# A change to a kernel

A Trainium2 kernel in Tile. Each change is traced through the code before it is run; then its result is given, and at the end why.

## The inputs

From the reference program:

~~~python
D_MODEL = 1024
BATCH = 1
SEQ = 256
DEPTH = 2
N_MIXERS = 2
N_ATTN_LAYERS = (DEPTH + 1) // 2
N_CONV_LAYERS = DEPTH // 2
RMS_EPS = 1e-6
HEAD_DIM = 64
N_Q_HEADS = D_MODEL // HEAD_DIM
N_KV_HEADS = 4
GROUP = N_Q_HEADS // N_KV_HEADS
WINDOW = 128
ROT_DIM = HEAD_DIM // 4
ROPE_THETA = 500000.0
QKV_DIM = (N_Q_HEADS + 2 * N_KV_HEADS) * HEAD_DIM
NEG_INF = -1e30
CONV_WIDTH = 3
PEER_HEADS = 8
N_KEYS = 128
N_EXPERTS = N_KEYS * N_KEYS
PEER_TOPK = 16
QUERY_DIM = 256
QUERY_HALF = QUERY_DIM // 2
TOKEN_BLOCK = 128
DEPTH_2 = 1
A_HEADS = 8
A_HEAD_DIM = 64
A_WIDTH = A_HEADS * A_HEAD_DIM
MOBA_BLOCK = 256
MOBA_TOPK = 3
MOBA_Q_CHUNK = 32
B_HEADS = 8
B_NOPE = 64
B_ROPE = 32
B_V = 64
B_WIDTH = B_HEADS * B_V
Q_LORA = 256
KV_LORA = 128
MLA_Q_BLOCK = 128
PEER_NKEYS = 128
PEER_EXPERTS = PEER_NKEYS * PEER_NKEYS
PEER_HALF = 128
PEER_QDIM = 2 * PEER_HALF
PEER_TOKEN_CHUNK = 128
ROPE_THETA_2 = 10000.0
IN_TOTAL = 3 * A_WIDTH + Q_LORA + KV_LORA + B_ROPE + 2 * D_MODEL
def setup_inputs(seed=0):
    out = dict(first_inputs(seed))
    for name, value in second_inputs(seed + 1).items():
        if name != "x":
            out[name + "_2"] = value
    return out
def setup_inputs(seed=0):
    import zlib
    import numpy as np
    out = dict(_drawn_inputs(seed))
    spreads = {}
    factors = {'norm_ffn': 3.209,
     'attn_q_norm': 3.907,
     'attn_k_norm': 3.449,
     'attn_sinks': 3.59,
     'mix_norm_g_2': 8.0,
     'q_norm_g_2': 8.0,
     'kv_norm_g_2': 8.0,
     'ffn_norm_g_2': 44.783,
     'final_norm_g_2': 7.45}
    for name, (base, spread) in spreads.items():
        noise = np.random.default_rng([zlib.crc32(name.encode()), seed]).standard_normal(out[name].shape)
        drawn = base * np.exp(spread * noise) if base else spread * noise
        out[name] = __import__('jax').numpy.asarray(drawn.astype(out[name].dtype))
    for name, factor in factors.items():
        out[name] = (out[name] * factor).astype(out[name].dtype)
    return out
~~~

## The kernel

This version passes the check below. Parts that the changes do not touch are left out, as marked.

~~~python
import itertools
import math
from contextlib import ExitStack
import numpy as np
import concourse.bass as bass
import concourse.tile as tile
from concourse import mybir
from concourse._compat import with_exitstack
F32 = mybir.dt.float32
F32R = mybir.dt.float32r
F16 = mybir.dt.float16
B16 = mybir.dt.bfloat16
I32 = mybir.dt.int32
U32 = mybir.dt.uint32
AF = mybir.ActivationFunctionType
ALU = mybir.AluOpType
AX = mybir.AxisListType
P = 128
S = 256
NTB = 2
D = 1024
KT = D // P
EPS = 1e-6
NEG = -1e30
CH = 1024
BIG = 4096
NH0, NKV0, HD = 16, 4, 64
ROT = 16
PH = 8
TOPK = 16
NKEY = 128
NQ = 8
JQ = NKEY // NQ
GSC = 2.0 ** 15
CONSTS = [("ident", P), ("cos0", NTB * ROT // 2), ("sin0", NTB * ROT // 2),
# ... lines 36 to 39 left out
OFF = {}
# ... lines 41 to 44 left out
NCONST = _o
TWO_PI_PARTS = []
# ... lines 47 to 53 left out
class Side:
    def __init__(self, k):
        self.k = k
        self.q = []
        self.debt = 0.0
    def add(self, cost, fn, search=False):
        self.q.append((cost, fn, search))
    def searching(self):
        return all(s for _, _, s in self.q[:2])
    def pump(self, budget):
        self.debt += budget
        with self.k.tc.issue_after(self.k.behind):
            while self.q and self.debt > 0:
                c, fn, _ = self.q.pop(0)
                fn()
                self.debt -= c
        if not self.q:
            self.debt = min(self.debt, 0.0)
    def spread(self, n):
        self.pump(sum(c for c, _, _ in self.q) / n)
    def flush(self):
        for _, fn, _ in self.q:
            fn()
        self.q = []
        self.debt = 0.0
class K:
    def __init__(self, ctx, tc):
        self.tc, self.nc = tc, tc.nc
        nc = self.nc
        pool = lambda name, bufs, **kw: ctx.enter_context(tc.tile_pool(name=name, bufs=bufs, **kw))
        self.one = pool("one", 1)
        self.raw = pool("raw", 5)
        self.spl = pool("spl", 5)
        self.quad = pool("quad", 1)
        self.big = pool("big", 3)
        self.w = pool("w", 2)
        self.sm = pool("sm", 24)
        self.ps_y = pool("ps_y", 4, space=bass.MemoryType.PSUM)
        self.ps_a = pool("ps_a", 2, space=bass.MemoryType.PSUM)
        self.ps_g = pool("ps_g", 2, space=bass.MemoryType.PSUM)
        self.n = 0
        self.behind = None
    def name(self, s):
        self.n += 1
        return f"{s}_{self.n}"
    def psy(self):
        return self.ps_y.tile([P, 512], F32, tag="y", name=self.name("psy"))
    def psa(self):
        return self.ps_a.tile([P, 512], F32, tag="a", name=self.name("psa"))
    def psg(self):
        return self.ps_g.tile([P, 512], F32, tag="g", name=self.name("psg"))
    def bigt(self, dt=F32):
        return self.big.tile([P, BIG], dt, tag="big", name=self.name("big"))
    def quadt(self):
        t = self.quad.tile([P, 4, BIG], F32, tag="quad", name=self.name("quad"))
        return [t[:, n] for n in range(4)], t
    def new_ring(self):
        self.ring, self.at = self.bigt(), 0
    def tmp(self):
        self.at = (self.at + 1) % 7
        return self.ring[:, self.at * 512:(self.at + 1) * 512]
    def bigr(self):
        t = self.bigt(F32R).rearrange("p (i k t) -> p i k t", i=2, t=S)
        return t[:, 0], t[:, 1]
    def wt(self):
        return self.w.tile([P, 512], F32, tag="wf", name=self.name("w"))
    def small(self, n, dt=F32):
        return self.sm.tile([P, 16], dt, tag="small", name=self.name("small"))[:, :n]
    def setup(self, consts, x, stage):
        nc = self.nc
        self.c = self.one.tile([P, NCONST], F32, tag="c", name="consts")
        a = OFF["g_mix0"][0] + 6 * KT
        nc.sync.dma_start(self.c[:, :a], consts[:, :a])
        self.ident = self.cv("ident")
        self.x = self.one.tile([P, NTB, D], F32, tag="x", name="x_sb")
        self.junk = self.one.tile([P, 512], F16, tag="junk", name="junk")
        self.ones = self.one.tile([P, P], F32, tag="ones", name="ones")
# ... lines 131 to 139 left out
            for n in range(2):
                self.norm_part(4 * n, 4)
        self.iota = self.one.tile([P, NKEY, 2], F16, tag="iota", name="iota")
        self.iota16 = self.one.tile([P, 16, 16], F16, tag="iota16", name="iota16")
    def masks_tile(self):
        self.masks = self.one.tile([P, 5 * P], B16, tag="masks", name="masks")
    def iotas(self, iot, masks):
        nc = self.nc
        for a, b in ((0, 512), (512, 640)):
            t = self.wt()
            nc.sync.dma_start(t[:, :b - a], masks[:, a:b])
            nc.vector.tensor_copy(self.masks[:, a:b], t[:, :b - a])
        t = self.wt()
        nc.sync.dma_start(t, iot)
        nc.vector.tensor_copy(self.iota.rearrange("p a b -> p (a b)"), t[:, :256])
        nc.vector.tensor_copy(self.iota16.rearrange("p a b -> p (a b)"), t[:, 256:])
    def cv(self, name):
        a, b = OFF[name]
        return self.c[:, a:b]
    def stream(self, src, n=CH, pool_l=False):
        nc = self.nc
        raw = self.raw.tile([P, CH], F32, tag="raw", name=self.name("raw"))[:, :n]
        nc.sync.dma_start(raw, src)
        h = self.spl.tile([P, CH], F32R, tag="h", name=self.name("h"))[:, :n]
        l = self.spl.tile([P, CH], F32R, tag="l", name=self.name("l"))[:, :n]
        nc.scalar.activation(h, raw, AF.Copy)
        eng = nc.gpsimd if pool_l else nc.vector
        ins = eng.tensor_sub(l, raw, h.bitcast(F32))
        if not pool_l:
            self.behind = ins.ins
        return h, l
    def new_squares(self):
        self.ss = self.small(2 * 4).rearrange("p (b n) -> p b n", b=NTB)
        self.nsq = 0
    def square(self, tb, n, xs):
        self.nsq = max(self.nsq, n + 1)
        self.nc.scalar.activation(self.junk[:, :xs.shape[-1]], xs, AF.Square,
                                  accum_out=self.ss[:, tb, n:n + 1])
    def squares(self):
        for n in range(2):
            for tb in range(NTB):
                self.square(tb, n, self.x[:, tb, n * 512:(n + 1) * 512])
    def rsqrt(self, v, n):
# ... lines 183 to 188 left out
        for _ in range(3):
# ... lines 190 to 199 left out
        return y
    def rstd(self, ss, width):
        ms = self.small(ss.shape[-1])
        self.nc.vector.tensor_scalar(ms, ss, 1.0 / width, EPS, op0=ALU.mult, op1=ALU.add)
        return self.rsqrt(ms, ss.shape[-1])
    def x_rstd(self):
        nc = self.nc
        ss = self.small(NTB)
        if self.nsq == 2:
            nc.vector.tensor_add(ss[:, :, None], self.ss[:, :, 0:1], self.ss[:, :, 1:2])
        else:
            nc.vector.tensor_reduce(ss, self.ss, axis=AX.X, op=ALU.add)
        return self.rstd(ss, D)
    def rms_scale(self, src, xn, width):
        nc = self.nc
        ss = self.small(NTB)
        nc.scalar.activation(xn[:, 0], src[:, 0], AF.Square, accum_out=ss[:, 0:1])
        nc.vector.scalar_tensor_tensor(xn[:, 1], src[:, 1], 1.0, src[:, 1], op0=ALU.mult,
                                       op1=ALU.mult, accum_out=ss[:, 1:2])
        r = self.rstd(ss, width)
        nc.scalar.activation(xn[:, 0], src[:, 0], AF.Identity, scale=r[:, 0:1])
        nc.vector.tensor_scalar_mul(xn[:, 1], src[:, 1], r[:, 1:2])
    def transpose_split(self, src, gain, kt, h, l, bank=None):
        nc = self.nc
        for k0 in range(0, kt, 2):
            nk = min(2, kt - k0)
            ps = (bank or self.psg)()
            p3 = ps.rearrange("p (k t) -> p k t", k=2)
            for k in range(nk):
                for tb in range(NTB):
                    o, a = p3[:, k, tb * P:(tb + 1) * P], src[:, tb, (k0 + k) * P:(k0 + k + 1) * P]
                    nc.tensor.transpose(o, a, self.ident)
            if gain is None:
                nc.scalar.activation(h[:, k0:k0 + nk], p3[:, :nk], AF.Copy)
                nc.vector.tensor_sub(l[:, k0:k0 + nk], p3[:, :nk], h[:, k0:k0 + nk].bitcast(F32))
            else:
                for k in range(nk):
                    g = gain[:, k0 + k:k0 + k + 1]
                    nc.scalar.activation(h[:, k0 + k], p3[:, k], AF.Identity, scale=g)
                    nc.vector.scalar_tensor_tensor(l[:, k0 + k], p3[:, k], g,
                                                   h[:, k0 + k].bitcast(F32),
                                                   op0=ALU.mult, op1=ALU.subtract)
    def hT_tiles(self):
        self.hT2 = self.one.tile([P, 2, KT, S], F32R, tag="hT", name=self.name("hT"))
        return self.hT2[:, 0], self.hT2[:, 1]
    GAINS = {"m0": "g_mix0", "p0": "g_ffn0", "m1": "g_mix1", "p1": "g_ffn1", "m2": "g_mix2",
             "p2": "g_ffn2"}
    def open_norm(self, stage):
        self.nt = None
        self.new_squares()
        if stage in self.GAINS:
            hl = self.bigr() if stage[0] == "p" else self.hT_tiles()
            self.nt = (self.cv(self.GAINS[stage]),) + tuple(hl)
    def norm_part(self, k0, nk, bank=None):
        if self.nt:
            g, h, l = self.nt
            self.transpose_split(self.x[:, :, k0 * P:(k0 + nk) * P], g[:, k0:k0 + nk], nk,
                                 h[:, k0:k0 + nk], l[:, k0:k0 + nk], bank)
    def normed(self):
        return self.nt[1:], self.x_rstd()
    def row(self, r, out):
        nc = self.nc
        t = self.wt()
        ps = self.psg()
        for tb in range(NTB):
            d = t[:, tb * P:(tb + 1) * P]
            nc.vector.tensor_scalar_mul(d, self.ident, r[:, tb:tb + 1])
            nc.tensor.matmul(ps[:, tb * P:(tb + 1) * P], self.ones, d, start=True, stop=True)
        nc.scalar.activation(out, ps[:, :S], AF.Copy)
    def p1(self, hT, W, n0, ps, tb, ks=None, first=True, last=True, outer=False):
        nc = self.nc
        hh, hl = hT
        ks = range(len(W)) if ks is None else ks
        parts = ((hh, 0), (hh, 1), (hl, 0))
        if outer:
            seq = [(x, part, k) for x, part in parts for k in ks]
        else:
            seq = [(x, part, k) for k in ks for x, part in parts]
        for n, (x, part, k) in enumerate(seq):
            nc.tensor.matmul(ps, x[:, k, tb * P:(tb + 1) * P], W[k][part][:, n0:n0 + 256],
                             start=first and n == 0, stop=last and n == len(seq) - 1)
    def p2(self, hT, W, n0, ps):
        nc = self.nc
        hh, hl = hT
        kt = len(W)
        for k, (wh, wl) in enumerate(W):
            a, b = wh[:, n0:n0 + P], wl[:, n0:n0 + P]
            nc.tensor.matmul(ps, a, hh[:, k, :], start=k == 0, stop=False)
            nc.tensor.matmul(ps, a, hl[:, k, :], start=False, stop=False)
            nc.tensor.matmul(ps, b, hh[:, k, :], start=False, stop=k == kt - 1)
    def load(self, parts, w, pool_l=False):
        out = []
        for src in parts:
            n = src.shape[-1]
            h, l = self.stream(src, n, pool_l)
            out += [(h[:, i:i + w], l[:, i:i + w]) for i in range(0, n, w)]
        return out
    def proj1(self, hT, src, pool_l=(False, False), outer=False):
        W = self.load([src[0]], 256, pool_l[0]) + self.load([src[1]], 256, pool_l[1])
        p3 = self.psa().rearrange("p (b n) -> p b n", b=NTB)
        for tb in range(NTB):
            self.p1(hT, W, 0, p3[:, tb], tb, outer=outer)
        return p3
    def proj2(self, hT, src, c, pool_l=(False, False)):
        p3 = self.psa().rearrange("p (k t) -> p k t", k=2)
        for n in range(2):
            self.p2(hT, self.load([src[2 * c + n]], P, pool_l[n]), 0, p3[:, n])
        return p3
    def out_early(self, yT, w, c, kt, bank):
        W = []
        for n in range((kt + 3) // 4):
            W += self.load([w[c][n]], 256)
        ps = [bank()[:, :256] for _ in range(NTB)]
        for tb in range(NTB):
            self.p1(yT, W, 0, ps[tb], tb, range(kt), True, False)
        return W, ps, kt
    def out_more(self, yT, w, c, e, kt):
        W, ps, k0 = e
        for n in range(len(W) // 4, (kt + 3) // 4):
            W += self.load([w[c][n]], 256)
        for tb in range(NTB):
            self.p1(yT, W, 0, ps[tb], tb, range(k0, kt), False, False)
        return W, ps, kt
    def add_out(self, yT, w, nxt, scale=None, early=()):
        nc = self.nc
        self.open_norm(nxt)
        for c in range(D // 256):
            if c < len(early):
                W, ps, kt = early[c]
                for n in range(len(W) // 4, 2):
                    W += self.load([w[c][n]], 256)
                for tb in range(NTB):
                    self.p1(yT, W, 0, ps[tb], tb, range(kt, KT), False, True)
            else:
                p3 = self.proj1(yT, w[c])
                ps = [p3[:, tb] for tb in range(NTB)]
            xs = self.x[:, :, c * 256:(c + 1) * 256]
            for tb in range(NTB):
                if scale is None:
                    nc.vector.tensor_add(xs[:, tb], ps[tb], xs[:, tb])
                else:
                    nc.vector.scalar_tensor_tensor(xs[:, tb], ps[tb], scale[:, tb:tb + 1],
                                                   xs[:, tb], op0=ALU.mult, op1=ALU.add)
            self.norm_part(2 * c, 2)
            for tb in range(NTB):
                self.square(tb, c, xs[:, tb])
    def rope(self, dst, src, cos, sin, half, nh):
# ... lines 347 to 353 left out
        sb = sin[:, :, None, :].to_broadcast([P, NTB, nh, half])
# ... lines 355 to 360 left out
        nc.vector.tensor_add(dst[:, :, :, half:2 * half], dst[:, :, :, half:2 * half], uv)
    def attn_pair(self, qT, kT, v, s, scale, sink, y):
        nc = self.nc
        s3 = s.rearrange("p (h n) -> p h n", h=2)
        scs = []
        for i in range(2):
            sc = self.psy()
            nc.tensor.matmul(sc[:, 0:P], qT[i][:, 0:P], kT[i][:, 0:P], start=True, stop=True)
            nc.tensor.matmul(sc[:, P:3 * P], qT[i][:, P:S], kT[i], start=True, stop=True)
            scs.append(sc)
        for i in range(2):
            for a, b, sc, mk in scale(i):
                nc.vector.scalar_tensor_tensor(s3[:, i, a:b], scs[i][:, a:b], sc, mk,
                                               op0=ALU.mult, op1=ALU.add)
        m = self.small(4).rearrange("p (b h) -> p b h", b=NTB)
        nc.vector.tensor_reduce(m[:, 0], s3[:, :, 0:P], axis=AX.X, op=ALU.max)
        nc.vector.tensor_reduce(m[:, 1], s3[:, :, P:3 * P], axis=AX.X, op=ALU.max)
        if sink is not None:
            sb = sink[:, None, :].to_broadcast([P, NTB, 2])
            nc.vector.tensor_max(m, m, sb)
        nm = self.small(4).rearrange("p (b h) -> p b h", b=NTB)
        nc.vector.tensor_scalar_mul(nm, m, -1.0)
        den = self.small(4).rearrange("p (b h) -> p b h", b=NTB)
        for i in range(2):
            nc.scalar.activation(s3[:, i, 0:P], s3[:, i, 0:P], AF.Exp, bias=nm[:, 0, i:i + 1],
                                 accum_out=den[:, 0, i:i + 1])
            nc.scalar.activation(s3[:, i, P:3 * P], s3[:, i, P:3 * P], AF.Exp,
                                 bias=nm[:, 1, i:i + 1], accum_out=den[:, 1, i:i + 1])
        e = None
        if sink is not None:
            e = self.small(4).rearrange("p (b h) -> p b h", b=NTB)
            nc.vector.tensor_add(e, nm, sb)
            nc.scalar.activation(e, e, AF.Exp)
        return lambda: self.attn_out(s3, v, den, e, y)
    def attn_out(self, s3, v, den, e, y):
        nc = self.nc
        if e is not None:
            nc.vector.tensor_add(den, den, e)
        rd = self.small(4).rearrange("p (b h) -> p b h", b=NTB)
        nc.vector.reciprocal(rd, den)
        pTs = []
        for i in range(2):
            pt = self.psy()
            for n in range(3):
                nc.tensor.transpose(pt[:, n * P:(n + 1) * P], s3[:, i, n * P:(n + 1) * P],
                                    self.ident)
            pT = self.tmp()
            nc.scalar.activation(pT[:, :3 * P], pt[:, :3 * P], AF.Copy)
            pTs.append(pT)
        pv = self.psg()[:, :4 * HD].rearrange("p (b h d) -> p b h d", b=NTB, h=2)
        for i in range(2):
            pT = pTs[i]
            nc.tensor.matmul(pv[:, 0, i], pT[:, 0:P], v[i](0), start=True, stop=True)
            nc.tensor.matmul(pv[:, 1, i], pT[:, P:2 * P], v[i](0), start=True, stop=False)
            nc.tensor.matmul(pv[:, 1, i], pT[:, 2 * P:3 * P], v[i](1), start=False, stop=True)
        nc.vector.tensor_mul(y, pv, rd[:, :, :, None].to_broadcast([P, NTB, 2, HD]))
    def mix0(self, w_qkv, w_o, nxt, tables):
        nc = self.nc
        b0, b1, b2, b3 = self.quadt()[0]
        yh, yl = self.bigr()
        self.new_ring()
        hT = self.nt[1:]
        W4 = []
        for n in range(2):
            for k in (2 * n, 2 * n + 1):
                self.norm_part(2 * k, 2, (self.psg, self.psa)[k % 2])
            W4 += self.load([w_qkv[4][n]], 256)
        self.squares()
        rx = self.x_rstd()
        self.masks_tile()
        own, band = self.masks[:, 2 * P:3 * P], self.masks[:, :2 * P]
        qkv = b0[:, :NTB * 1536].rearrange("p (b n) -> p b n", b=NTB)
        rq = b0[:, 3072:3072 + 32].rearrange("p (c b h) -> p c b h", c=4, b=NTB)
        qT = b1[:, :2048].rearrange("p (h t) -> p h t", t=S)
        kT = b1[:, 2048:3072].rearrange("p (h t) -> p h t", t=S)
        kd = b1[:, 3072:4096].rearrange("p (b g r d) -> p b g r d", b=NTB, g=4, r=2)
        ss = [b2[:, i * 768:(i + 1) * 768] for i in range(5)]
        y = b3[:, :2048].rearrange("p (b n) -> p b n", b=NTB)
        cos = self.cv("cos0").rearrange("p (b d) -> p b d", b=NTB)
        sin = self.cv("sin0").rearrange("p (b d) -> p b d", b=NTB)
        def head_norm(c, gain, p3):
            v = qkv[:, :, c * 256:(c + 1) * 256]
            v4 = v.rearrange("p b (h d) -> p b h d", d=HD)
            sq = self.tmp()
            for tb in range(NTB):
                s = sq[:, tb * 256:(tb + 1) * 256]
                nc.scalar.activation(s, p3[tb], AF.Square, scale=rx[:, tb:tb + 1])
                nc.vector.scalar_tensor_tensor(v4[:, tb], p3[tb].rearrange("p (h d) -> p h d", d=HD),
                                               rx[:, tb:tb + 1],
                                               gain[:, None, :].to_broadcast([P, 4, HD]),
                                               op0=ALU.mult, op1=ALU.mult)
            self.rope(v4, v4, cos, sin, ROT // 2, 4)
            ms = self.small(8)
            nc.vector.tensor_reduce(ms, sq.rearrange("p (g d) -> p g d", d=HD), axis=AX.X,
                                    op=ALU.add)
            r = self.rstd(ms, HD).rearrange("p (b h) -> p b h", b=NTB)
            return v4, r
        def attn(hp):
            g = hp // 2
            qs = [qT[i * HD:(i + 1) * HD, hp, :] for i in range(2)]
            ks = [kT[i * HD:(i + 1) * HD, g, :] for i in range(2)]
            vf = lambda kb: qkv[:, kb, 1280 + g * HD:1280 + (g + 1) * HD]
            r = lambda tb, i: rq[:, g, tb, (2 * hp + i) % 4:(2 * hp + i) % 4 + 1]
            return self.attn_pair(qs, ks, [vf, vf], ss[hp % 5],
                           lambda i: [(0, P, r(0, i), own), (P, 3 * P, r(1, i), band)],
                           self.cv("sink")[:, 2 * hp:2 * hp + 2],
                           y[:, :, hp * P:(hp + 1) * P].rearrange("p b (h d) -> p b h d", h=2))
        def outs(p):
            hp, fn = p
            fn()
            if hp % 2:
                k = slice(hp - 1, hp + 1)
                self.transpose_split(y[:, :, (hp - 1) * P:(hp + 1) * P], None, 2, yh[:, k], yl[:, k])
        def norm(c, p3):
            if c == 4:
                v4, r = head_norm(c, self.cv("kg"), p3)
                rb = r[:, :, :, None].to_broadcast([P, NTB, 4, HD])
                nc.vector.tensor_mul(kd[:, :, :, 0, :], v4, rb)
                nc.scalar.activation(kd[:, :, :, 1, :], kd[:, :, :, 0, :], AF.Copy)
            elif c == 5:
                for tb in range(NTB):
                    nc.scalar.activation(qkv[:, tb, c * 256:(c + 1) * 256], p3[tb],
                                         AF.Identity, scale=rx[:, tb:tb + 1])
            else:
                _, r = head_norm(c, self.cv("qg"), p3)
                nc.vector.tensor_scalar_mul(rq[:, c], r, 1.0 / math.sqrt(HD))
        def turn(c):
            if c == 5:
                return
            for i in range(2 if c == 4 else 1):
                ps = self.psg()
                p3 = ps.rearrange("p (g t) -> p g t", g=2)
                for g in range(2):
                    for tb in range(NTB):
                        if c == 4:
                            src = kd[:, tb, 2 * i + g].rearrange("p r d -> p (r d)")
                        else:
                            a = c * 256 + g * P
                            src = qkv[:, tb, a:a + P]
                        nc.tensor.transpose(p3[:, g, tb * P:(tb + 1) * P], src, self.ident)
                dst = kT[:, 2 * i:2 * i + 2] if c == 4 else qT[:, 2 * c:2 * c + 2]
                nc.scalar.activation(dst, p3, AF.Copy)
        pend, prev = [], None
        for c in (4, 0, 5, 1, 2, 3, None):
            if c == 4:
                p3 = [self.psy()[:, :256] for _ in range(NTB)]
                seq = [(x, part, tb, k) for kk in (range(4), range(4, KT))
                       for x, part in ((hT[0], 0), (hT[1], 0), (hT[0], 1))
                       for tb in range(NTB) for k in kk]
                for x, part, tb, k in seq:
                    nc.tensor.matmul(p3[tb], x[:, k, tb * P:(tb + 1) * P], W4[k][part],
                                     start=x is hT[0] and part == 0 and k == 0,
                                     stop=part == 1 and k == KT - 1)
            elif c is not None:
                p3 = self.proj1(hT, w_qkv[c], (False, False), True)
                if c == 0:
                    tables()
                p3 = [p3[:, tb] for tb in range(NTB)]
            if c is not None:
                norm(c, p3)
            if prev is not None:
                turn(prev)
            if prev not in (None, 4, 5):
                for hp in (2 * prev, 2 * prev + 1):
                    pend.append((hp, attn(hp)))
                    if len(pend) > 2:
                        outs(pend.pop(0))
            prev = c
            if c == 3:
                early = [self.out_early((yh, yl), w_o, 0, 4, self.psa)]
        early = [self.out_more((yh, yl), w_o, 0, early[0], 6),
                 self.out_early((yh, yl), w_o, 1, 4, self.psy)]
        for p in pend:
            outs(p)
        self.add_out((yh, yl), w_o, nxt, None, early)
    def mix1(self, w_in, w_out, nxt):
        nc = self.nc
        b0, b1 = self.quadt()[0][:2]
        yh, yl = self.bigr()
        hT, rx = self.normed()
        r2 = b0[:, :S]
        self.row(rx, r2)
        nc.vector.tensor_mul(r2, r2, r2)
        zz = b1[:, :KT * (S + 2)].rearrange("p (k t) -> p k t", k=KT)
        cs = [b0[:, 2048 + i * 512:2560 + i * 512].rearrange("p (k t) -> p k t", k=2)
              for i in range(2)]
        ts = [b0[:, 3072 + i * S:3072 + (i + 1) * S] for i in range(4)]
        cw = self.cv("convw").rearrange("p (j k) -> p j k", j=3)
        nc.vector.memset(zz[:, :, 0:2], 0.0)
        for i in range(4):
            pc = self.proj2(hT, w_in, 4 + i)
            nc.vector.tensor_mul(cs[i % 2], pc, r2[:, None, :].to_broadcast([P, 2, S]))
            pu = self.proj2(hT, w_in, 8 + i)
            nc.vector.tensor_mul(zz[:, 2 * i:2 * i + 2, 2:], pu, cs[i % 2])
            tt = []
            for n in range(2):
                k = 2 * i + n
                t = ts[(2 * i + n) % 4]
                nc.vector.tensor_scalar_mul(t, zz[:, k, 0:S], cw[:, 0, k:k + 1])
                nc.vector.scalar_tensor_tensor(t, zz[:, k, 1:S + 1], cw[:, 1, k:k + 1], t,
                                               op0=ALU.mult, op1=ALU.add)
                nc.vector.scalar_tensor_tensor(t, zz[:, k, 2:S + 2], cw[:, 2, k:k + 1], t,
                                               op0=ALU.mult, op1=ALU.add)
                tt.append(t)
            pb = self.proj2(hT, w_in, i)
            for n in range(2):
                k = 2 * i + n
                nc.vector.tensor_mul(tt[n], pb[:, n], tt[n])
                nc.scalar.activation(yh[:, k], tt[n], AF.Copy)
                nc.vector.tensor_sub(yl[:, k], tt[n], yh[:, k].bitcast(F32))
        self.add_out((yh, yl), w_out, nxt, rx)
    def rope_tables(self, pos_d):
        tab = self.one.tile([P, 2, NTB, 48], F32, tag="tab", name="ropetab")
        self.tab = tab
        return [(2.0, lambda: self.rope_angles(pos_d, tab)), (5.0, lambda: None),
                (0.1, lambda: self.rope_sines(tab))]
    def rope_angles(self, pos_d, tab):
# ... lines 578 to 584 left out
        ang, q, r = t[:, :n], t[:, n:2 * n], t[:, 2 * n:3 * n]
        fr = self.cv("freq")
        for tb in range(NTB):
            nc.vector.tensor_scalar_mul(ang[:, tb * 48:(tb + 1) * 48], fr, pf[:, tb:tb + 1])
# ... lines 589 to 594 left out
        c, s = (tab[:, i].rearrange("p b d -> p (b d)") for i in range(2))
        nc.vector.tensor_scalar(s, r, 3.1415925, -3.1415925, op0=ALU.min, op1=ALU.max)
        nc.vector.scalar_tensor_tensor(c, s, -1.0, s, op0=ALU.mult, op1=ALU.max)
        nc.vector.tensor_scalar(c, c, -1.0, 0.5 * math.pi, op0=ALU.mult, op1=ALU.add)
    def rope_sines(self, tab):
        t = tab.rearrange("p i b d -> p (i b d)")
        self.nc.scalar.activation(t, t, AF.Sin)
    def mix2(self, w_in, w_gate, w_qup, w_kvup, w_ba, w_bb, w_out, nxt):
        nc = self.nc
        mask = self.masks[:, 2 * P:]
        (b0, b1, b2, b3), _ = self.quadt()
        b4 = self.bigt()
        rr = self.bigt(F32R)
        self.new_ring()
        tab = self.tab
        cosA, sinA = tab[:, 0, :, 0:32], tab[:, 1, :, 0:32]
# ... lines 611 to 616 left out
        yah, yal, ybh, ybl = (r3(rr[:, i * 1024:(i + 1) * 1024]) for i in range(4))
        hT, rx = self.normed()
        rrow = self.ring[:, 3584:3840]
        self.row(rx, rrow)
# ... lines 621 to 623 left out
        ss = [b2[:, 2048 + i * 768:2816 + i * 768] for i in range(2)]
# ... lines 625 to 628 left out
        def pj(c):
            p3 = self.proj1(hT, w_in[c])
            for tb in range(NTB):
                nc.scalar.activation(proj[:, tb, c * 256:(c + 1) * 256], p3[:, tb], AF.Identity,
                                     scale=rx[:, tb:tb + 1])
        def up(W, hTn, n, dst):
            for n0 in range(0, n, 256):
                p3 = self.psa().rearrange("p (b n) -> p b n", b=NTB)
                for tb in range(NTB):
                    self.p1(hTn, W, n0, p3[:, tb], tb)
                nc.scalar.activation(dst[:, :, n0:n0 + 256], p3, AF.Copy)
# ... lines 640 to 658 left out
        for hp in range(4):
# ... lines 660 to 674 left out
        def gate(c):
            p3 = self.proj2(hT, w_gate, c)
            nc.vector.tensor_mul(p3, p3, rrow[:, None, :].to_broadcast([P, 2, S]))
            g = ga if c < 4 else gb
            k = 2 * (c % 4)
            nc.scalar.activation(g[:, k:k + 2], p3, AF.Tanh, scale=0.5)
        pend = []
        for hp in range(4):
# ... lines 683 to 699 left out
        for hp in range(4):
# ... lines 701 to 732 left out
    def peer(self, w_q, keys_d, u_d, v_d, nxt, extra=None):
# ... lines 734 to 744 left out
        hT = hh, hl = self.hT_tiles()
        hT2 = self.hT2
        side = Side(self)
        T = lambda n: self.one.tile([P, S], F16, tag=n, name=self.name(n))
        i1T, i2T = T("i1T"), T("i2T")
        gT2 = self.one.tile([P, S // 2, 2, 2], F16, tag="gT", name=self.name("gT"))
        gT = [gT2[:, :, k] for k in range(2)]
        rrow = self.one.tile([P, S], F32, tag="rrow", name=self.name("rrow"))
        self.row(rx, rrow)
        def rescale(k):
            t = self.wt().rearrange("p (k t) -> p k t", k=2)
            nc.gpsimd.tensor_add(t, hq[0][:, k:k + 2].bitcast(F32), hq[1][:, k:k + 2].bitcast(F32))
            nc.vector.tensor_mul(t, t, rrow[:, None, :].to_broadcast([P, 2, S]))
            nc.scalar.activation(hh[:, k:k + 2], t, AF.Copy)
            nc.vector.tensor_sub(hl[:, k:k + 2], t, hh[:, k:k + 2].bitcast(F32))
        def top16(src, v, ix):
            nc.vector.max(v[:, 0:8], src)
            nc.vector.max_index(ix[:, 0:8], v[:, 0:8], src)
            nc.vector.match_replace(src, v[:, 0:8], src, -3.0e38)
            nc.vector.max(v[:, 8:16], src)
            nc.vector.max_index(ix[:, 8:16], v[:, 8:16], src)
        def stage1(h, tb, q):
            top16(sv[:, h, tb, q], val[:, tb, h, q], idx[:, tb, h, q])
        cand = pa[:, 0:1024].rearrange("p (g n) -> p g n", n=64)
        v3 = [val[:, :, :, q].rearrange("p b h n -> p (b h) n") for q in range(2)]
        def cands():
            for o, a0, na, nb in ((0, 0, 1, 16), (16, 1, 3, 8), (40, 4, 4, 4), (56, 8, 8, 1)):
                c = cand[:, :, o:o + na * nb].rearrange("p g (a b) -> p g a b", b=nb)
                sh = [P, 16, na, nb]
                nc.vector.tensor_add(c, v3[0][:, :, a0:a0 + na, None].to_broadcast(sh),
                                     v3[1][:, :, None, 0:nb].to_broadcast(sh))
        def stage2(g):
            top16(cand[:, g], best[:, g // PH, g % PH], pos[:, g // PH, g % PH])
        pab = [pa[:, 1024:1280], pa[:, 1280:1536]]
        pf, t1, t2, t3 = (pa[:, 1536 + n * S:1536 + (n + 1) * S] for n in range(4))
        def decode0():
            pu = pos.rearrange("p b h n -> p (b h n)")
            a = pab[0]
            nc.vector.tensor_copy(pf, pu)
            for t, op, n in ((t1, ALU.logical_shift_right, 3), (t2, ALU.logical_shift_right, 2)):
                nc.vector.tensor_scalar(t.bitcast(U32), pu, n, None, op0=op)
            nc.vector.tensor_scalar(a, t1.bitcast(U32), -1.0, 0.0, op0=ALU.add, op1=ALU.max)
            nc.vector.tensor_copy(t3, t2.bitcast(U32))
            nc.vector.scalar_tensor_tensor(a, t3, -6.0, a, op0=ALU.add, op1=ALU.max)
            nc.vector.scalar_tensor_tensor(a, pf, -48.0, a, op0=ALU.add, op1=ALU.max)
        def decode1():
            pu = pos.rearrange("p b h n -> p (b h n)")
            nc.vector.tensor_scalar(t3.bitcast(U32), pu, 7, None, op0=ALU.bitwise_and)
            nc.vector.tensor_copy(t1, t3.bitcast(U32))
            nc.vector.tensor_scalar(t3.bitcast(U32), pu, 3, None, op0=ALU.bitwise_and)
            nc.vector.tensor_copy(t2, t3.bitcast(U32))
        def decode2():
            b = pab[1]
            nc.vector.tensor_sub(t3, pf, t1)
            nc.vector.scalar_tensor_tensor(t3, pf, 16.0, t3, op0=ALU.is_ge, op1=ALU.mult)
            nc.vector.tensor_sub(b, pf, t3)
            nc.vector.tensor_sub(t3, t1, t2)
            nc.vector.scalar_tensor_tensor(t3, pf, 40.0, t3, op0=ALU.is_ge, op1=ALU.mult)
            nc.vector.tensor_sub(b, b, t3)
            nc.vector.scalar_tensor_tensor(t3, pf, 56.0, t2, op0=ALU.is_ge, op1=ALU.mult)
            nc.vector.tensor_sub(b, b, t3)
        abb = pa[:, 1536:1664].bitcast(F16).rearrange("p (g s) -> p g s", s=16)
        ixb = pa[:, 1664:1920].bitcast(F16).rearrange("p (g a r) -> p g a r", a=16, r=2)
        def lookup_in(q):
            nc.vector.tensor_copy(abb.rearrange("p g s -> p (g s)"), pab[q])
            nc.vector.tensor_copy(ixb.rearrange("p (b h) a r -> p b h a r", b=NTB),
                                  idx[:, :, :, q, :, None].to_broadcast([P, NTB, PH, 16, 2]))
# ... lines 812 to 828 left out
        def gsub():
            top = self.small(16)
            nc.vector.tensor_copy(top[:, :, None], b3[:, :, 0:1])
            nc.vector.tensor_sub(b3, b3, top[:, :, None].to_broadcast([P, 16, 16]))
        def gexp():
            nc.scalar.activation(bf, bf, AF.Exp)
        def gnorm():
            sm = self.small(16)
            nc.vector.tensor_reduce(sm, b3, axis=AX.X, op=ALU.add)
            rc = self.small(16)
            nc.vector.reciprocal(rc, sm)
            nc.vector.tensor_mul(b3, b3, rc[:, :, None].to_broadcast([P, 16, 16]))
        def tposes():
# ... lines 842 to 852 left out
            nc.vector.tensor_sub(gT[1], r, gT[0])
        def scores(h, qT):
            ps = self.psg().rearrange("p (b q n) -> p b q n", b=NTB, q=2)
            for q in range(2):
                for tb in range(NTB):
                    nc.tensor.matmul(ps[:, tb, q], qT[:, q * S + tb * P:q * S + (tb + 1) * P],
                                     keys[:, 2 * h + q], start=True, stop=True)
            for tb in range(NTB):
                nc.scalar.activation(sv[:, h, tb], ps[:, tb], AF.Identity, scale=rx[:, tb:tb + 1])
            for tb in range(NTB):
                for q in range(2):
                    side.add(1.6, lambda tb=tb, q=q: stage1(h, tb, q), True)
# ... lines 865 to 900 left out
        def ggroup(hf, tg):
            r8 = lambda a: a[:, tg * 8:tg * 8 + 8].rearrange("p (r s) -> p r s", s=2)[:, :, None, :]
            E1 = self.w.tile([P, 4, NKEY, 2], F16, tag="wf", name=self.name("E1"))
            E2 = self.w.tile([P, 4, 64, 2], F16, tag="E2", name=self.name("E2"))
# ... lines 905 to 909 left out
            Eg = self.w.tile([P, 4, 2, 64, 2], F16, tag="Eg", name=self.name("Eg"))
# ... lines 911 to 914 left out
            G = self.psg()
# ... lines 916 to 927 left out
        def both(W, ps):
            for k, (a, b) in enumerate(W):
                two = [(ps, a, hT2[:, :, k, :]), (ps[:, :S], b, hh[:, k, :])]
                if k == KT - 1:
                    two.reverse()
                for n, (o, w, x) in enumerate(two):
                    nc.tensor.matmul(o, w, x, start=k == 0 and n == 0, stop=k == KT - 1 and n == 1)
        def a_phase(q, pump, lpool, banks):
# ... lines 936 to 940 left out
            for jj in range(0, JQ, 2):
# ... lines 942 to 944 left out
                for j in range(2):
                    uh, ul = self.stream(u_d[q * JQ + jj + j], pool_l=lpool(jj + j))
                    W = [(uh[:, k * P:(k + 1) * P], ul[:, k * P:(k + 1) * P]) for k in range(KT)]
# ... lines 948 to 964 left out
        def v_load(q, jj, lpool):
            vh, vl = self.stream(v_d[q * JQ + jj], pool_l=lpool(jj))
            wc = gA[q][:, jj]
            wh = self.w.tile([P, S], F32R, tag="wh", name=self.name("wh"), bufs=3)
            wl = self.w.tile([P, S], F32R, tag="wl", name=self.name("wl"), bufs=3)
            nc.scalar.activation(wh, wc, AF.Copy)
            nc.vector.tensor_sub(wl, wc, wh.bitcast(F32))
            return (wh, vh), (wh, vl), (wl, vh)
        def v_mult(prods, tb, ns, first, last):
            for i, (a, b) in enumerate(prods):
                for n in ns:
                    nc.tensor.matmul(ys[tb][n], a[:, tb * P:(tb + 1) * P],
                                     b[:, n * 512:(n + 1) * 512],
                                     start=first and i == 0, stop=last and i == 2)
# ... lines 979 to 1024 left out
        for tb, d in parts:
            nc.gpsimd.tensor_mul(xg[:, tb, d], self.x[:, tb, d], fg[:, d])
        r = self.x_rstd()
        for i, (tb, d) in enumerate(parts):
# ... lines 1029 to 1033 left out
@with_exitstack
def kernel_body(ctx: ExitStack, tc: tile.TileContext, a: dict, out: bass.AP,
                           stages=("m0", "p0", "m1", "p1", "m2", "p2", "f")):
    k = K(ctx, tc)
# ... lines 1038 to 1044 left out
        for _, fn in k.rope_tables(a["pos"]):
            fn()
    for i, s in enumerate(stages):
        nxt = (stages + (None,))[i + 1]
# ... lines 1049 to 1062 left out
        for tb in range(NTB):
            nc.sync.dma_start(out[0, tb * P:(tb + 1) * P, :], k.x[:, tb])
def _wl(w, cw):
    kk, n = w.shape
    kt = kk // P
    return np.ascontiguousarray(w.reshape(kt, P, n // cw, cw).transpose(2, 1, 0, 3)
                                .reshape(n // cw, P, kt * cw))
def _prep(i):
# ... lines 1071 to 1073 left out
    col = lambda g: g.reshape(-1, P).T
    pos = np.arange(S, dtype=f)
    frq = lambda th, d: (th ** (-np.arange(0, d, 2) / d)).astype(f)
    fr0 = frq(500000.0, ROT)
    ang = (pos[:, None] * fr0[None, :]).astype(f).astype(np.float64)
    tb8 = lambda t: t.astype(f).reshape(NTB, P, -1).transpose(1, 0, 2).reshape(P, -1)
    c = {
        "ident": np.eye(P, dtype=f), "cos0": tb8(np.cos(ang)), "sin0": tb8(np.sin(ang)),
        "freq": bc(np.concatenate([frq(10000.0, 64), frq(10000.0, 32)])),
        "g_mix0": col(i["norm_mix"][0]), "g_mix1": col(i["norm_mix"][1]),
        "g_ffn0": col(i["norm_ffn"][0]), "g_ffn1": col(i["norm_ffn"][1]),
        "g_mix2": col(i["mix_norm_g_2"][0]), "g_ffn2": col(i["ffn_norm_g_2"][0]),
        "qg": bc(i["attn_q_norm"][0]), "kg": bc(i["attn_k_norm"][0]),
        "sink": bc(i["attn_sinks"][0]),
        "convw": i["conv_w"][0].reshape(3, KT, P).transpose(2, 0, 1).reshape(P, -1),
        "g_cq": col(i["q_norm_g_2"][0]), "g_ckv": col(i["kv_norm_g_2"][0]),
    }
    a = {"x": i["x"], "consts": np.concatenate([c[n] for n, _ in CONSTS], axis=1)}
    q, k = np.arange(P)[:, None], np.arange(P)[None, :]
    own = np.where(k <= q, f(0), f(NEG))
    a["masks"] = np.concatenate([np.where(k > q, f(0), f(NEG)), own, own, np.zeros((P, P), f),
                                 own], axis=1)
    a["iota"] = np.array(bc(np.concatenate([np.repeat(np.arange(NKEY, dtype=f), 2),
                                            np.repeat(np.arange(16, dtype=f), 16)])))
    half = lambda t: t.reshape(-1, P, 2, CH).transpose(0, 2, 1, 3)
    a["w_qkv"] = half(_wl(i["attn_w_qkv"][0], 256))
    a["w_o"] = half(_wl(i["attn_w_o"][0], 256))
    a["conv_in"] = _wl(i["conv_w_in"][0], 128)
    a["conv_out"] = half(_wl(i["conv_w_out"][0], 256))
    w = i["w_in_2"][0]
    a["w_in"] = half(_wl(np.concatenate([w[:, :1952], np.zeros((D, 96), f)], axis=1), 256))
    a["w_gate"] = _wl(w[:, 1952:], 128)
    a["w_qup"] = i["w_q_up_2"][0].reshape(2, P, 768)
# ... lines 1107 to 1109 left out
    a["w_out"] = half(_wl(i["w_out_2"][0], 256))
    a["pos"] = np.ascontiguousarray(i["positions_2"][0].reshape(NTB, P).T)
    a["fgain"] = np.array(bc(i["final_norm_g_2"]))
    sub = [i["peer_sub_keys"][0], i["peer_sub_keys"][1],
           np.stack([i["peer_sub_keys_1_2"][0], i["peer_sub_keys_2_2"][0]], axis=1)]
    us = [i["peer_u"][0], i["peer_u"][1], i["peer_expert_u_2"][0]]
    vs = [i["peer_v"][0], i["peer_v"][1], i["peer_expert_v_2"][0]]
    qs = [i["peer_w_query"][0], i["peer_w_query"][1], i["w_peer_query_2"][0]]
# ... lines 1118 to 1125 left out
def kernel(**inputs):
# ... lines 1127 to 1130 left out
    for name, a in _prep(inputs).items():
        a = np.ascontiguousarray(a)
        arrays[f"in_{name}_dram"] = a
        args[name] = nc.dram_tensor(f"in_{name}_dram", a.shape, mybir.dt.from_np(a.dtype),
                                    kind="ExternalInput").ap()
    out = nc.dram_tensor("out_0_dram", (1, S, D), F32, kind="ExternalOutput").ap()
# ... lines 1137 to 1141 left out
~~~

## The check

Each version is built for the chip and then run in the instruction-level simulator with its race detector on. The run must end, and the outputs must be finite and agree with the reference within bounds. A version can fail by a data race, a semaphore race, a deadlock, NaN or inf, wrong values, a read of memory that it has not written, or a refusal by the build. The simulator fills memory that was never written with NaN and refuses most reads of bytes that still belong to an earlier tile. Tile gives a tile its slot at its first write; tiles of one tag take their slots in the order in which the code first writes them, while other ready work may be reordered; a deadlock over slots is found when the kernel is built.

## Change 1, to the kernel above

~~~diff
--- before.py
+++ after.py
@@ -87,7 +87,7 @@
         self.quad = pool("quad", 1)
         self.big = pool("big", 3)
         self.w = pool("w", 2)
-        self.sm = pool("sm", 24)
+        self.sm = pool("sm", 20)
         self.ps_y = pool("ps_y", 4, space=bass.MemoryType.PSUM)
         self.ps_a = pool("ps_a", 2, space=bass.MemoryType.PSUM)
         self.ps_g = pool("ps_g", 2, space=bass.MemoryType.PSUM)
@@ -143,6 +143,8 @@
         self.iota16 = self.one.tile([P, 16, 16], F16, tag="iota16", name="iota16")
     def masks_tile(self):
         self.masks = self.one.tile([P, 5 * P], B16, tag="masks", name="masks")
+        self.identb = self.one.tile([P, P], B16, tag="identb", name="identb")
+        self.nc.vector.tensor_copy(self.identb, self.ident)
     def iotas(self, iot, masks):
         nc = self.nc
         for a, b in ((0, 512), (512, 640)):
@@ -392,7 +394,37 @@
             nc.vector.tensor_add(e, nm, sb)
             nc.scalar.activation(e, e, AF.Exp)
         return lambda: self.attn_out(s3, v, den, e, y)
-    def attn_out(self, s3, v, den, e, y):
+    def attn_masked(self, qT, kT, v, s, r, sink, y, banks):
+        nc = self.nc
+        mask = self.masks[:, 2 * P:]
+        s3 = s.rearrange("p (h n) -> p h n", h=2)
+        scs = []
+        for i in range(2):
+            sc = banks[0]()
+            nc.tensor.matmul(sc[:, 0:P], qT[i][:, 0:P], kT[i][:, 0:P], start=True, stop=False)
+            nc.tensor.matmul(sc[:, 0:P], self.identb, mask[:, 0:P], start=False, stop=True)
+            nc.tensor.matmul(sc[:, P:3 * P], qT[i][:, P:S], kT[i], start=True, stop=False)
+            nc.tensor.matmul(sc[:, P:3 * P], self.identb, mask[:, P:3 * P], start=False, stop=True)
+            scs.append(sc)
+        m = self.small(4).rearrange("p (b h) -> p b h", b=NTB)
+        for i in range(2):
+            nc.vector.tensor_reduce(m[:, 0, i:i + 1], scs[i][:, 0:P], axis=AX.X, op=ALU.max)
+            nc.vector.tensor_reduce(m[:, 1, i:i + 1], scs[i][:, P:3 * P], axis=AX.X, op=ALU.max)
+        nc.vector.tensor_mul(m, m, r)
+        sb = sink[:, None, :].to_broadcast([P, NTB, 2])
+        nc.vector.tensor_max(m, m, sb)
+        nm = self.small(4).rearrange("p (b h) -> p b h", b=NTB)
+        nc.vector.tensor_scalar_mul(nm, m, -1.0)
+        den = self.small(4).rearrange("p (b h) -> p b h", b=NTB)
+        for i in range(2):
+            for b, c in ((0, slice(0, P)), (1, slice(P, 3 * P))):
+                nc.scalar.activation(s3[:, i, c], scs[i][:, c], AF.Exp, bias=nm[:, b, i:i + 1],
+                                     scale=r[:, b, i:i + 1], accum_out=den[:, b, i:i + 1])
+        e = self.small(4).rearrange("p (b h) -> p b h", b=NTB)
+        nc.vector.tensor_add(e, nm, sb)
+        nc.scalar.activation(e, e, AF.Exp)
+        return lambda: self.attn_out(s3, v, den, e, y, banks[1], banks[2])
+    def attn_out(self, s3, v, den, e, y, bank=None, bank2=None):
         nc = self.nc
         if e is not None:
             nc.vector.tensor_add(den, den, e)
@@ -400,14 +432,14 @@
         nc.vector.reciprocal(rd, den)
         pTs = []
         for i in range(2):
-            pt = self.psy()
+            pt = (bank or self.psy)()
             for n in range(3):
                 nc.tensor.transpose(pt[:, n * P:(n + 1) * P], s3[:, i, n * P:(n + 1) * P],
                                     self.ident)
             pT = self.tmp()
             nc.scalar.activation(pT[:, :3 * P], pt[:, :3 * P], AF.Copy)
             pTs.append(pT)
-        pv = self.psg()[:, :4 * HD].rearrange("p (b h d) -> p b h d", b=NTB, h=2)
+        pv = (bank2 or self.psg)()[:, :4 * HD].rearrange("p (b h d) -> p b h d", b=NTB, h=2)
         for i in range(2):
             pT = pTs[i]
             nc.tensor.matmul(pv[:, 0, i], pT[:, 0:P], v[i](0), start=True, stop=True)
@@ -428,7 +460,6 @@
         self.squares()
         rx = self.x_rstd()
         self.masks_tile()
-        own, band = self.masks[:, 2 * P:3 * P], self.masks[:, :2 * P]
         qkv = b0[:, :NTB * 1536].rearrange("p (b n) -> p b n", b=NTB)
         rq = b0[:, 3072:3072 + 32].rearrange("p (c b h) -> p c b h", c=4, b=NTB)
         qT = b1[:, :2048].rearrange("p (h t) -> p h t", t=S)
@@ -460,17 +491,16 @@
             qs = [qT[i * HD:(i + 1) * HD, hp, :] for i in range(2)]
             ks = [kT[i * HD:(i + 1) * HD, g, :] for i in range(2)]
             vf = lambda kb: qkv[:, kb, 1280 + g * HD:1280 + (g + 1) * HD]
-            r = lambda tb, i: rq[:, g, tb, (2 * hp + i) % 4:(2 * hp + i) % 4 + 1]
-            return self.attn_pair(qs, ks, [vf, vf], ss[hp % 5],
-                           lambda i: [(0, P, r(0, i), own), (P, 3 * P, r(1, i), band)],
-                           self.cv("sink")[:, 2 * hp:2 * hp + 2],
-                           y[:, :, hp * P:(hp + 1) * P].rearrange("p b (h d) -> p b h d", h=2))
-        def outs(p):
-            hp, fn = p
-            fn()
-            if hp % 2:
-                k = slice(hp - 1, hp + 1)
-                self.transpose_split(y[:, :, (hp - 1) * P:(hp + 1) * P], None, 2, yh[:, k], yl[:, k])
+            r = rq[:, g, :, 2 * (hp % 2):2 * (hp % 2) + 2]
+            done[hp] = self.attn_masked(qs, ks, [vf, vf], ss[hp % 5], r,
+                                        self.cv("sink")[:, 2 * hp:2 * hp + 2],
+                                        y[:, :, hp * P:(hp + 1) * P]
+                                        .rearrange("p b (h d) -> p b h d", h=2),
+                                        (self.psy, self.psg, self.psg if hp > 3 else self.psa))
+        done = {}
+        def turn_y(hp):
+            k = slice(hp, hp + 2)
+            self.transpose_split(y[:, :, hp * P:(hp + 2) * P], None, 2, yh[:, k], yl[:, k])
         def norm(c, p3):
             if c == 4:
                 v4, r = head_norm(c, self.cv("kg"), p3)
@@ -500,39 +530,74 @@
                         nc.tensor.transpose(p3[:, g, tb * P:(tb + 1) * P], src, self.ident)
                 dst = kT[:, 2 * i:2 * i + 2] if c == 4 else qT[:, 2 * c:2 * c + 2]
                 nc.scalar.activation(dst, p3, AF.Copy)
-        pend, prev = [], None
-        for c in (4, 0, 5, 1, 2, 3, None):
-            if c == 4:
-                p3 = [self.psy()[:, :256] for _ in range(NTB)]
-                seq = [(x, part, tb, k) for kk in (range(4), range(4, KT))
-                       for x, part in ((hT[0], 0), (hT[1], 0), (hT[0], 1))
-                       for tb in range(NTB) for k in kk]
-                for x, part, tb, k in seq:
-                    nc.tensor.matmul(p3[tb], x[:, k, tb * P:(tb + 1) * P], W4[k][part],
-                                     start=x is hT[0] and part == 0 and k == 0,
-                                     stop=part == 1 and k == KT - 1)
-            elif c is not None:
-                p3 = self.proj1(hT, w_qkv[c], (False, False), True)
-                if c == 0:
-                    tables()
-                p3 = [p3[:, tb] for tb in range(NTB)]
-            if c is not None:
-                norm(c, p3)
-            if prev is not None:
-                turn(prev)
-            if prev not in (None, 4, 5):
-                for hp in (2 * prev, 2 * prev + 1):
-                    pend.append((hp, attn(hp)))
-                    if len(pend) > 2:
-                        outs(pend.pop(0))
-            prev = c
-            if c == 3:
-                early = [self.out_early((yh, yl), w_o, 0, 4, self.psa)]
-        early = [self.out_more((yh, yl), w_o, 0, early[0], 6),
-                 self.out_early((yh, yl), w_o, 1, 4, self.psy)]
-        for p in pend:
-            outs(p)
-        self.add_out((yh, yl), w_o, nxt, None, early)
+        p3 = [self.psy()[:, :256] for _ in range(NTB)]
+        seq = [(x, part, tb, k) for kk in (range(4), range(4, KT))
+               for x, part in ((hT[0], 0), (hT[1], 0), (hT[0], 1))
+               for tb in range(NTB) for k in kk]
+        for x, part, tb, k in seq:
+            nc.tensor.matmul(p3[tb], x[:, k, tb * P:(tb + 1) * P], W4[k][part],
+                             start=x is hT[0] and part == 0 and k == 0,
+                             stop=part == 1 and k == KT - 1)
+        norm(4, p3)
+        def chunk(c):
+            W = self.load([w_qkv[c][0]], 256) + self.load([w_qkv[c][1]], 256)
+            p3 = self.psa().rearrange("p (b n) -> p b n", b=NTB)
+            for tb in range(NTB):
+                self.p1(hT, W, 0, p3[:, tb], tb, outer=True)
+                yield
+            norm(c, [p3[:, tb] for tb in range(NTB)])
+            yield
+        def early(c, bank):
+            self.early.append(self.out_early((yh, yl), w_o, c, 4, bank))
+        def more(c, kt):
+            self.early[c] = self.out_more((yh, yl), w_o, c, self.early[c], kt)
+        self.early = []
+        whole = lambda c: list(chunk(c))
+        whole(0)
+        tables()
+        turn(4)
+        whole(5)
+        turn(0)
+        attn(0)
+        q = chunk(1)
+        next(q)
+        attn(1)
+        next(q)
+        done[0]()
+        next(q)
+        q = chunk(2)
+        next(q)
+        done[1]()
+        turn(1)
+        attn(2)
+        next(q)
+        turn_y(0)
+        attn(3)
+        next(q)
+        q = chunk(3)
+        done[2]()
+        next(q)
+        turn(2)
+        attn(4)
+        done[3]()
+        next(q)
+        attn(5)
+        turn_y(2)
+        next(q)
+        done[4]()
+        early(0, self.psa)
+        turn(3)
+        attn(6)
+        done[5]()
+        attn(7)
+        turn_y(4)
+        early(1, self.psy)
+        done[6]()
+        more(0, 6)
+        done[7]()
+        more(1, 6)
+        turn_y(6)
+        self.add_out((yh, yl), w_o, nxt, None, self.early)
     def mix1(self, w_in, w_out, nxt):
         nc = self.nc
         b0, b1 = self.quadt()[0][:2]
@@ -601,7 +666,7 @@
         self.nc.scalar.activation(t, t, AF.Sin)
     def mix2(self, w_in, w_gate, w_qup, w_kvup, w_ba, w_bb, w_out, nxt):
         nc = self.nc
-        mask = self.masks[:, 2 * P:]
+        mask = self.masks[:, :3 * P]
         (b0, b1, b2, b3), _ = self.quadt()
         b4 = self.bigt()
         rr = self.bigt(F32R)
@@ -1091,7 +1156,7 @@
     a = {"x": i["x"], "consts": np.concatenate([c[n] for n, _ in CONSTS], axis=1)}
     q, k = np.arange(P)[:, None], np.arange(P)[None, :]
     own = np.where(k <= q, f(0), f(NEG))
-    a["masks"] = np.concatenate([np.where(k > q, f(0), f(NEG)), own, own, np.zeros((P, P), f),
+    a["masks"] = np.concatenate([own, np.zeros((P, P), f), own, np.where(k > q, f(0), f(NEG)),
                                  own], axis=1)
     a["iota"] = np.array(bc(np.concatenate([np.repeat(np.arange(NKEY, dtype=f), 2),
                                             np.repeat(np.arange(16, dtype=f), 16)])))
~~~

### Trace

1. The diff, hunk by hunk.
 - `sm` goes from 24 to 20 slots of 64 B per partition.
 - `masks_tile` adds `identb`, [128,128] bf16 in pool `one`, copied from `self.ident`.
 - New `attn_masked`: two score banks from `banks[0]`, mask added by matmul, max and exp read straight from PSUM. `attn_out` gains bank arguments for `pt` and `pv`.
 - `mix0`: `own, band` and `outs` go. `attn` stores closures in `done`; `turn_y` is new. The loop over chunks becomes a written-out order with a generator `chunk`.
 - `mix2` takes `self.masks[:, :3 * P]`.
 - `_prep` reorders the five mask blocks.

2. Space. `identb` is 128·2 = 256 B per partition; four fewer small slots give back 4·64 = 256 B. The two cancel, so SBUF does not grow. PSUM stays at 4+2+2 = 8 banks.

3. Do 20 small slots still suffice? Slots come from a free pool, so what counts is how many are alive. In `mix0` `rx` persists. Each `attn` makes `m`, `nm`, `den`, `e`, and only `den` and `e` outlive it until `done[hp]`. At most two attentions are outstanding: attn(0) and attn(1) before done[0]; attn(6) and attn(7) after done[5]. That is 1 + 4 + about 5 temporaries in an attention, or a few in `rstd`. `rsqrt` is partly unseen, but its tiles other than `y` end inside it. In printed code elsewhere, `gsub` and `gnorm` hold at most a few. Nothing approaches 20.

4. Mask layout. New blocks: 0 own, 1 zeros, 2 own, 3 `k > q`, 4 own. `attn_masked` takes `masks[:, 2P:]`: columns 0:P are own for token block 0, and P:3P are (`k > q`, own) for block 1, which is what the old `own` and `band` held. `mix2` had own, zeros, own at 2P: and gets the same three blocks at :3P. All 640 columns are still copied by `iotas`.

5. Are `masks` and `identb` written before they are read? `identb` is written right at its creation from `self.ident`, which was loaded by `nc.sync.dma_start(self.c[:, :a], ...)` and used by earlier transposes. `masks` is filled by `iotas`, whose call sits in unseen lines; `tables()` is the likely caller. It ran before any `attn` previously, and `tables()` now runs after `whole(0)` and before `attn(0)`. Does `norm(0)`, now ahead of `tables()`, need anything from it? It reads `rx`, `cos`, `sin` and `qg`. `norm(4)` already read the first three and `kg` before `tables()` in the passing order; who loads `qg` is in left-out setup lines, and nothing printed ties it to `tables`.

6. Accumulation flags. For each i the order is: score into 0:P `start=True`, mask into 0:P `start=False`, score into P:3P `start=True`, mask into P:3P `start=False`. The Trainium skill's PSUM page states that a first matmul clears the written bits of the whole bank on its quadrants. The second start therefore clears 0:P's bits, but that group has ended and its data stay. No two groups are open together, so the sums hold.

7. Row tiles. `qT[1]` starts at partition 64 with K = 64, while `identb` spans all 128 rows, both into one bank. Can they collide as different row tiles? The TensorE page says that LDWEIGHTS overlaps an in-flight matmul only when row groups differ, and that matmuls start and end in program order. The identity covers row groups 2 and 3 as well, so it shares the cells of the score matmul. The two genuinely disjoint tiles, rows 0–63 and 64–127, go to separate `psy` banks as before.

8. Operand legality and values. The mask product is bf16 by bf16 to fp32 PSUM, `identb.T @ mask = mask`; the off-diagonal terms are 0·(-1e30), finite. Unmasked scores gain exactly 0. The reductions read one PSUM tensor each into [P,1]. The exp has `scale=r[:, b, i:i+1]`, a [P,1] SBUF operand.

9. Is the softmax the same? Before: max and exp of score·r + mask. Now: max(score + mask)·r, then exp(r·(score + mask) − m). `r` is an rsqrt over 8, positive, so max commutes. A masked entry is -1e30·r; even r = 1e-3 gives -1e27 and exp 0, and r = 125 gives a finite -1.25e32. `rq[:, g, :, 2*(hp%2):+2]` gives [P,2,2]; the old index `(2*hp+i)%4` equals 2(hp%2)+i, so hp = 7 takes g 3, heads 2 and 3.

10. Generator trips. `chunk(1)`: first `next` loads and multiplies tb 0, the second tb 1, the third runs `norm(1)` and then yields. Chunks 2 and 3 get three `next` calls each too. turn(1) follows norm(1); attn(2) follows turn(1). norm(2) precedes turn(2) and attn(4). norm(3) precedes turn(3) and attn(6). done[0] reads V, written by `whole(5)`.

11. PSUM slots in program order.
 - `psy`: each attn holds two, freed by its own exps; `early(1, self.psy)` takes two after attn(7), the last user in `mix0`'s attention.
 - `psa`: chunk(1) holds one and done[0]'s `pv` one; likewise done[1] with chunk(2), done[3] with chunk(3). `early(0, self.psa)` takes both after norm(3); done[4] to done[7] have `hp > 3`, so `pv` goes to `psg`. In `add_out`, c = 2 calls `proj1` only after c = 0 has drained the two.
 - `psg`: two `pt`, each freed by its copy, then `pv`; `turn` and `turn_y` never overlap these in program order. Program-order demand never exceeds the slots, so no cycle arises.

12. Output chunks. early(0) reads k 0..3 after turn_y(0) and turn_y(2), which follow done[1] and done[3]. more(c, 6) reads k 4, 5 after turn_y(4), after done[5]. turn_y(6) precedes `add_out`, which finishes `range(6, 8)`. `out_more` loads part 1, making W eight long, so `add_out` loads nothing more. Two `h`/`l` slots of five stay held; the remaining three serve `proj1`'s two streams.

13. Scratch reuse. `ss[hp % 5]`: attn(5) rewrites slot 0 long after done[0]. `tmp` pieces are used inside one `attn_out` or one `head_norm`, and no yield falls inside either.

14. Forecast. No fault was found. The riskiest new access is the full-row mask matmul accumulating into a bank just written by a 64-row score matmul; program order of matmuls on shared row groups and `start=False` close it. Unseen setup lines leave a small doubt. The version is expected to pass.

Verdict before the run: it passes the check (chance of passing: 84 in 100).

### Result

The version passed the check. It also gave the right result on a Trainium2 chip.

## Why change 1 passed

A near version deadlocked:

~~~text
DeadlockException: Deadlock detected!
Tile psa_164_1081 (needed by I-1082, InstMatmult from kernel.py::445) is waiting for a slot of tag 'a' of pool 'ps_a' (bufs=2); all of that tag's slots are held by psa_152_1009, psa_153_1010.
Tile h_208_1374 (needed by I-1376, InstActivation from kernel.py::167) is waiting for a slot of tag 'h' of pool 'spl' (bufs=5); all of that tag's slots are held by h_182_1178, h_189_1217, h_197_1294, h_200_1300, h_205_1368.
Tile raw_245_1625 (needed by I-1626, InstDMACopy from kernel.py::164) is waiting for a slot of tag 'raw' of pool 'raw' (bufs=5); all of that tag's slots are held by raw_207_1372, raw_227_1477, raw_230_1507, raw_235_1540, raw_239_1582.
[cut]
~~~

From that version to this one:

~~~diff
--- before.py
+++ after.py
@@ -497,5 +497,5 @@
                                         y[:, :, hp * P:(hp + 1) * P]
                                         .rearrange("p b (h d) -> p b h d", h=2),
-                                        (self.psy, self.psg, self.psa))
+                                        (self.psy, self.psg, self.psg if hp > 3 else self.psa))
         done = {}
         def turn_y(hp):
~~~

The place most easily broken is `ps_a`, with two slots. `early(0, self.psa)` takes both for partial sums, and they are freed only when `add_out` reads them after its matmuls over `range(kt, KT)`. Those matmuls need `yh, yl` of k 6 and 7, hence `turn_y(6)`, hence `done[6]` and `done[7]`; and they follow `more(0, 6)` into the same two tiles, which needs k 4 and 5, hence `turn_y(4)`, hence `done[5]`. An attention output that takes `psa` after `early(0, self.psa)` therefore waits on tiles that wait on it.

The line that prevents this is `(self.psy, self.psg, self.psg if hp > 3 else self.psa)`. The near version had plain `self.psa` there. Its message has `psa_164_1081` waiting while `psa_152_1009` and `psa_153_1010` hold both slots. Counting `self.name` calls on from 153 through `turn(3)` (one), `attn(6)` (six) and `done[5]` (`rd`, two `pt`, then `pv`) gives 164: it is the `pv` of `done[5]`, and 152 and 153 are the early pair. The `h` and `raw` lines are likely later loads backed up behind it.

`done[0]` to `done[3]` may keep `psa`, since at most one projection tile is alive beside each. The old kernel always took `pv` from `psg`. The rule, that a tile waits until a slot of its tag is released, comes from the message and the code.

The trace in hindsight. The decisive step is 11: it has `early(0, self.psa)` take both slots and `done[4]` to `done[7]` go to `psg` because `hp > 3`, which is the near version's fault closed. Step 12 supplies the other half, that `add_out` finishes `range(6, 8)` only after `turn_y(6)`. Step 14 named the mask matmul as the riskiest access, while the near run broke on the `ps_a` slots. Step 5 rested on left-out lines (who calls `iotas`, who loads `qg`) and step 3 on part of `rsqrt`; the passed check, build and simulator run together, settles those, and the chip run gave the right result. The row-tile question of step 7 is settled on the chip only as far as that run goes.

To carry over. When a change reorders work so that an early partial sum holds every PSUM slot of a tag, check that nothing its closing matmuls depend on asks for that tag in between, counting slots in program order.
